# A change to a kernel

A Trainium2 kernel in raw Bass. Each change is traced through the code before it is run; then its result is given, and at the end why.

## The inputs

From the reference program:

~~~python
D_MODEL = 1024
BATCH = 1
SEQ = 256
DEPTH = 2
CTX_LEN = 256
GRID_W = 64
EPS = 1e-6
NA_HEADS = 8
NA_HEAD_DIM = 64
NA_WIDTH = NA_HEADS * NA_HEAD_DIM
NA_WIN_ROWS = 8
NA_WIN_COLS = 16
ROPE_THETA = 10000.0
ROT_HALF = NA_HEAD_DIM // 2
HG_HEADS = 4
HG_KEY_DIM = 128
HG_VAL_DIM = 128
HG_KEY_WIDTH = HG_HEADS * HG_KEY_DIM
HG_VAL_WIDTH = HG_HEADS * HG_VAL_DIM
HG_CHUNK = 64
GATE_FLOOR = 1e-30
IN_WIDTH = 3 * NA_WIDTH + 3 * HG_KEY_WIDTH + 2 * HG_VAL_WIDTH + 2 * D_MODEL
N_EXPERTS = 16
N_GROUPS = 4
EXPERTS_PER_GROUP = N_EXPERTS // N_GROUPS
TOP_K = 2
EXPERT_FF = 512
MASK_VALUE = -1e9
kernel_name = "hybrid_na_hgrn2_grouped_moe_dit"
_drawn_inputs = setup_inputs
def setup_inputs(seed: int = 0) -> dict:
    key = jax.random.key(seed)
    ks = jax.random.split(key, 24)
    D = D_MODEL
    def nrm(k, shape, scale):
        return jax.random.normal(k, shape, jnp.float32) * scale
    return {
        'x': nrm(ks[0], (BATCH, SEQ, D), 1.0),
        'c': nrm(ks[1], (BATCH, D), 1.0),
        'ctx': nrm(ks[2], (BATCH, CTX_LEN, D), 1.0),
        'c_ctx': nrm(ks[3], (D,), 1.0),
        'w_ada': nrm(ks[4], (DEPTH, D, 6 * D), 0.5 * D ** -0.5),
        'b_ada': nrm(ks[5], (DEPTH, 6 * D), 0.02),
        'norm1_g': 1.0 + nrm(ks[6], (DEPTH, D), 0.02),
        'w_in': nrm(ks[7], (DEPTH, D, IN_WIDTH), D ** -0.5),
        'na_rel_bias': nrm(ks[8], (DEPTH, NA_HEADS, 2 * NA_WIN_ROWS - 1, 2 * NA_WIN_COLS - 1), 0.1),
        'hg_lower_fwd': nrm(ks[9], (DEPTH, HG_KEY_WIDTH), 0.1),
        'hg_lower_bwd': nrm(ks[10], (DEPTH, HG_KEY_WIDTH), 0.1),
        'hg_norm_g': 1.0 + nrm(ks[11], (DEPTH, HG_VAL_DIM), 0.02),
        'w_na_o': nrm(ks[12], (DEPTH, NA_WIDTH, D), NA_WIDTH ** -0.5),
        'w_hg_o': nrm(ks[13], (DEPTH, HG_VAL_WIDTH, D), HG_VAL_WIDTH ** -0.5),
        'w_out': nrm(ks[14], (DEPTH, D, D), D ** -0.5),
        'norm2_g': 1.0 + nrm(ks[15], (DEPTH, D), 0.02),
        'w_router': nrm(ks[16], (D, N_EXPERTS), D ** -0.5),
        'router_bias': nrm(ks[17], (N_EXPERTS,), 0.01),
        'w_gate': nrm(ks[18], (DEPTH, N_EXPERTS, D, EXPERT_FF), D ** -0.5),
        'w_up': nrm(ks[19], (DEPTH, N_EXPERTS, D, EXPERT_FF), D ** -0.5),
        'w_down': nrm(ks[20], (DEPTH, N_EXPERTS, EXPERT_FF, D), EXPERT_FF ** -0.5),
        'final_g': 1.0 + nrm(ks[21], (D,), 0.02),
    }
def setup_inputs(seed=0):
    import zlib
    import numpy as np
    out = dict(_drawn_inputs(seed))
    spreads = {}
    factors = {'norm1_g': 3.862,
     'na_rel_bias': 6.673,
     'hg_lower_fwd': 5.843,
     'hg_lower_bwd': 8.0,
     'hg_norm_g': 4.19,
     'final_g': 7.61,
     'norm2_g': 3.032}
    for name, (base, spread) in spreads.items():
        noise = np.random.default_rng([zlib.crc32(name.encode()), seed]).standard_normal(out[name].shape)
        drawn = base * np.exp(spread * noise) if base else spread * noise
        out[name] = __import__('jax').numpy.asarray(drawn.astype(out[name].dtype))
    for name, factor in factors.items():
        out[name] = (out[name] * factor).astype(out[name].dtype)
    return out
~~~

## The kernel

This version passes the check below. Parts that the changes do not touch are left out, as marked.

~~~python
import numpy as np
import concourse.bass as bass
from concourse import mybir
from contextlib import ExitStack
D = 1024
SEG = 256
TOK = 2 * SEG
DEPTH = 2
P = 128
KT = D // P
GRID_W = 64
WIN_COLS = 16
NA_HEADS = 8
# ... lines 14 to 16 left out
N_EXPERTS = 16
N_GROUPS = 4
PER_GROUP = N_EXPERTS // N_GROUPS
FF = 512
SLOTS = 4
SLOT = 4096
# ... lines 23 to 28 stand in the diff
VEC_FINAL = VEC_N2 + DEPTH * KT
VEC_LOWER = VEC_FINAL + KT
VEC_HGAIN = VEC_LOWER + 2 * DEPTH * HG_HEADS
VEC_COND = VEC_HGAIN + DEPTH
# ... lines 33 to 42 stand in the diff
    def fixed(name, shape, dtype=f32, offset=None):
        size = int(np.prod(shape[1:])) * (1 if dtype == u8 else 4)
        where = at[0] if offset is None else offset
        if offset is None:
            at[0] += (size + 31) // 32 * 32
        return nc.alloc_sbuf_tensor_at(name, shape, dtype, offset=where)
    xT = fixed("xT", [P, KT, TOK])
    hT = fixed("hT", [P, KT, TOK])
    ring = fixed("ring", [P, SLOTS, SLOT])
    const = fixed("const", [P, C_N])
# ... lines 53 to 56 left out
    mod = fixed("mod", [P, DEPTH, 48, 2])
    gain1 = fixed("gain1", [P, DEPTH, KT, 2])
    gain2 = fixed("gain2", [P, DEPTH, KT, 2])
# ... lines 60 to 71 stand in the diff
    rot = const[:, C_ROT:C_ROT + P]
# ... lines 73 to 78 stand in the diff
    qh = fixed("qh", [P, 8, SEG], offset=A0)
    kf = fixed("kf", [P, 8, SEG], offset=A0 + 8 * KB)
    kb = fixed("kb", [P, 8, SEG], offset=A0 + 16 * KB)
# ... lines 82 to 89 left out
    C0 = B0 + 40 * KB
# ... lines 91 to 93 left out
    END = C0 + 16 * KB
# ... lines 95 to 102 left out
    ona = fixed("ona", [P, 4, TOK], offset=A0 + 24 * KB)
    pt = [fixed(f"pt{i}", [P, 4, SEG], offset=A0 + 32 * KB + 4 * KB * i) for i in range(2)]
    bias = fixed("bias", [P, NA_HEADS, 2, 4 * GRID_W], offset=B0 + 24 * KB)
# ... lines 106 to 129 stand in the diff
        bank = [ctx.enter_context(nc.psum_tensor(f"bank{i}", [P, 512], f32)) for i in range(8)]
        block = ctx.enter_context(nc.Block())
        loads = []
        def slot_of(key):
            return loads.index(key)
# ... lines 135 to 147 left out
        ready, reader, last_use, spent = {}, {}, {}, {}
        in_bank = [None] * 8
        counts = {}
        slot_spent = {}
        jobs = [0]
        def read_by(key):
            return sem[reader[key][0]], reader[key][1]
        def is_ready(key):
# ... lines 156 to 168 stand in the diff
                b = jobs[0] % 8
                jobs[0] += 1
                if in_bank[b] is not None:
                    pe.wait_ge(*read_by(in_bank[b]))
                in_bank[b] = key
                counts[who] = counts.get(who, 0) + 1
                ready[key] = (b, jobs[0])
                reader[key] = (who, counts[who])
                return bank[b]
            pe.wait_ge(sem["const_loaded"], 16)
            pe.wait_ge(sem["cond_ready"], 1)
            def ada_rows(l, s):
                pe.wait_ge(*full(("ada", l, s)))
                w = slot(("ada", l, s)).rearrange("p (k n) -> p k n", k=KT)
                o = open_bank(("ada", l, s), "ada_row")
# ... lines 184 to 190 stand in the diff
                n = (l * 12 + s) % 2
                for j in range(4):
                    mm = T.transpose(o[:, 2 * j:2 * j + 2], adarow[:, n, j * P:(j + 1) * P], ident[0:2, 0:2])
                mm.then_inc(sem["psum_ready"], 1)
# ... lines 195 to 199 left out
            def mean_square(key, count, lo):
                o = open_bank(key, "norm_std")
                for k in range(KT):
                    pe.wait_ge(sem["square_ready"], count * KT + k + 1)
                    mm = T.matmul(o[:, lo:TOK], ones, square[:, k % 2, lo:TOK], start=(k == 0), stop=(k == KT - 1))
                    if k < KT - 1:
                        mm.then_inc(sem["square_used"], 1)
                mm.then_inc(sem["psum_ready"], 1)
            def project(l, s, c, who, lo):
                w = slot(("in", l, s)).rearrange("p (k n) -> p k n", k=KT)
                o = open_bank(("in", l, s, c), who)
                for k in range(KT):
                    mm = T.matmul(o[:, lo:TOK], w[:, k, c * P:(c + 1) * P], hT[:, k, lo:TOK],
# ... lines 213 to 219 stand in the diff
                for k in range(KT):
# ... lines 221 to 227 stand in the diff
                if stop <= 10 * l + 1:
                    break
                lo = 0 if l == 0 else SEG
# ... lines 231 to 265 left out
                                mm.then_inc(sem["psum_ready"], 1)
# ... lines 267 to 274 left out
                            mm.then_inc(sem["psum_ready"], 1)
# ... lines 276 to 283 left out
                                mm.then_inc(sem["psum_ready"], 1)
# ... lines 285 to 302 left out
                    mm.then_inc(sem["psum_ready"], 1)
# ... lines 304 to 313 left out
                        .then_inc(sem["psum_ready"], 1)
# ... lines 315 to 321 left out
                for n in range(per + 4):
# ... lines 323 to 328 left out
                                 start=True, stop=True).then_inc(sem["psum_ready"], 1)
                    m = n - 2
                    if 0 <= m < per:
# ... lines 332 to 334 left out
                        for k in range(2 if q < 2 else 4):
                            mm = T.transpose(o[:, k * P:(k + 1) * P], probs[(before + m) % 3][:, k * P:(k + 1) * P], ident)
                        mm.then_inc(sem["psum_ready"], 1)
                    m = n - 4
                    if m >= 0 and m % 2 == 1:
# ... lines 340 to 344 left out
                        for k in range(nk):
                            mm = T.matmul(o[r:r + 64, 0:SEG], navv[:, k, h * 64:(h + 1) * 64],
                                          pt[(m // 2) % 2][:, k, :], start=(k == 0), stop=(k == nk - 1))
                        mm.then_inc(sem["psum_ready"], 1)
# ... lines 349 to 355 left out
                        .then_inc(sem["psum_ready"], 1)
                for br, (first, wo, src) in enumerate(((8, "nao", ona), (10, "hgo", oh))):
                    pe.wait_ge(*full((wo, l)))
                    if br == 0:
                        pe.wait_ge(*read_by(("PV", l, per // 2 - 1)))
# ... lines 361 to 363 left out
                    for d in range(KT):
                        if d % 4 == 0:
                            pe.wait_ge(*full(("in", l, first + d // 4)))
                        project(l, first + d // 4, d % 4, "gate_sig", lo)
                        o = open_bank(("y", l, br, d), "merged_ready")
                        for k in range(4):
# ... lines 370 to 376 stand in the diff
                    if d % 4 == 0:
                        pe.wait_ge(*full(key))
                    w = slot(key).rearrange("p (k n) -> p k n", k=KT)
                    o = open_bank(("out", l, d), "x_updated")
                    for k in range(KT):
                        mm = T.matmul(o[:, lo:TOK], w[:, k, (d % 4) * P:(d % 4 + 1) * P], merged[:, k, lo:TOK],
# ... lines 383 to 389 stand in the diff
                pe.wait_ge(sem["h_ready"], KT * (2 * l + 2))
                o = open_bank(("route", l), "route_done")
                for t in range(2 * (l > 0), 4):
                    for k in range(KT):
# ... lines 394 to 438 stand in the diff
        def _(sp):
            sp.dma_start(vec[:], A["vec"]).then_inc(sem["vec_loaded"], 16)
            sp.dma_start(const[:], A["const"]).then_inc(sem["const_loaded"], 16)
# ... lines 442 to 449 left out
            def fill(n):
                src, k = source(loads[n])
                sp.dma_start(ring[:, n % SLOTS, :].rearrange("p (k n) -> p k n", k=k), src)\
                    .then_inc(slot_full[n % SLOTS], 16)
            for n in range(SLOTS):
                fill(n)
            sp.dma_start(xT[:], A["xT"].rearrange("(k p) n -> p k n", p=P)).then_inc(sem["x_loaded"], 16)
            sp.dma_start(levmask_f[:], A["levmask"]).then_inc(sem["x_loaded"], 16)
            sp.dma_start(router[:], A["w_router"].rearrange("(k p) n -> p k n", p=P)).then_inc(sem["x_loaded"], 16)
            n = SLOTS
            for l in range(DEPTH):
                base = slot_of(("moe", l, 0, 0))
# ... lines 462 to 488 stand in the diff
                for i in range(SLOTS):
                    sp.wait_ge(slot_full[i], 16 * sum(1 for m in range(n) if m % SLOTS == i))
                sp.wait_ge(sem["x_loaded"], 48)
            if stop > 30:
                for k in range(KT):
                    sp.wait_ge(sem["h_ready"], KT * 4 + k + 1)
                    sp.dma_start(out[k * P:(k + 1) * P, :], hT[:, k, SEG:TOK]).then_inc(sem["out_stored"], 16)
                sp.wait_ge(sem["out_stored"], 16 * KT)
        @block.scalar
        def _(act):
            chained = [0]
            def link(ins):
                chained[0] += 1
                ins.then_inc(sem["act_chain"], 1)
                act.wait_ge(sem["act_chain"], chained[0])
# ... lines 504 to 514 left out
                S.activation(adarow[:, n % 2, :], result(("ada", l, s))[0:2, :], ACT.Copy).then_inc(sem["ada_row"], 1)
            def norm(key, count, lo, tail):
                for k in range(KT):
                    if k >= 2:
                        act.wait_ge(sem["square_used"], (KT - 1) * count + k - 1)
                    elif count:
                        act.wait_ge(*is_ready(prev_ms(key)))
                    if count == 0:
                        act.wait_ge(sem["x_loaded"], 48)
                    else:
                        act.wait_ge(*tail(k))
                    S.activation(square[:, k % 2, lo:TOK], xT[:, k, lo:TOK], ACT.Square)\
                        .then_inc(sem["square_ready"], 1)
                act.wait_ge(*is_ready(key))
                act.wait_ge(sem["epsv_ready"], 1)
                if count:
                    act.wait_ge(sem["normed_ready"], KT * count)
                S.activation(rstd[:, lo:TOK], result(key)[:, lo:TOK], ACT.Sqrt, scale=1.0 / D, bias=epsv[:, 0:1])\
                    .then_inc(sem["norm_std"], 1)
            def head_std(l, h, lo):
                act.wait_ge(*is_ready(("oms", l, h)))
# ... lines 536 to 541 left out
                        ("ms", 2, 0): ("ms", 1, 1)}[key]
            for l in range(DEPTH):
                if stop <= 10 * l + 1:
# ... lines 545 to 551 stand in the diff
                                 result(("in", l, 3, c))[:, lo:TOK], ACT.Silu).then_inc(sem["q_ready"], 1)
                for way, k_to in enumerate((kf, kb)):
                    if way == 1:
                        act.wait_ge(sem["log_out"], 2 * l + 1)
                    for c in range(4):
                        key = ("in", l, 4 + way, c)
                        act.wait_ge(*is_ready(key))
# ... lines 559 to 631 left out
                            .then_inc(sem["na_pt"], 1)
# ... lines 633 to 644 left out
                for n in range(16):
                    br, d = n // 8, n % 8
                    key = ("in", l, (8, 10)[br] + d // 4, d % 4)
                    act.wait_ge(*is_ready(key))
                    if n >= 2:
                        act.wait_ge(sem["merged_ready"], 16 * l + n - 1)
                    S.activation(gsig[:, n % 2, lo:TOK], result(key)[:, lo:TOK], ACT.Sigmoid)\
                        .then_inc(sem["gate_sig"], 1)
                if stop <= 10 * l + 5:
                    break
                norm(("ms", l, 1), 2 * l + 1, lo, lambda k: (sem["x_updated"], 8 * l + k + 1))
                act.wait_ge(*is_ready(("route", l)))
# ... lines 657 to 672 stand in the diff
                if stop <= 10 * l + 3:
                    break
                pool.wait_ge(sem["const_loaded"], 16)
                pool.wait_ge(sem["bias_loaded"], 16 * 32 * (l + 1))
                for h in range(NA_HEADS):
# ... lines 678 to 680 left out
                    wide = [P, 8, GRID_W]
                    G.tensor_tensor(b, back, wmul.unsqueeze(1).to_broadcast(wide), ALU.mult).then_inc(sem["pool_chain"], 1)
                    pool.wait_ge(sem["pool_chain"], 8 * l + h + 1)
                    G.tensor_tensor(b, b, wneg.unsqueeze(1).to_broadcast(wide), ALU.add).then_inc(sem["bias_ready"], 1)
        @block.vector
        def _(dve):
            chained = [0]
            def link(ins):
                chained[0] += 1
                ins.then_inc(sem["dve_chain"], 1)
                dve.wait_ge(sem["dve_chain"], chained[0])
# ... lines 692 to 720 left out
            def norm(count, lo, gain, shift):
                dve.wait_ge(sem["norm_std"], count + 1)
                link(V.reciprocal(rstd[:, lo:TOK], rstd[:, lo:TOK]))
                for k in range(KT):
                    V.tensor_tensor(normed[:, k % 2, lo:TOK], xT[:, k, lo:TOK], rstd[:, lo:TOK], ALU.mult)\
                     .then_inc(sem["normed_ready"], 1)
                    dve.wait_ge(sem["normed_ready"], KT * count + k + 1)
                    for sg in range(1 if lo else 0, 2):
                        a = slice(sg * SEG, (sg + 1) * SEG)
                        if shift is None:
                            op = V.tensor_scalar(hT[:, k, a], normed[:, k % 2, a], gain[:, k:k + 1], None, ALU.mult)
                        else:
                            op = V.tensor_scalar(hT[:, k, a], normed[:, k % 2, a], gain[:, k, 1 - sg:2 - sg],
                                                 shift[:, k, 1 - sg:2 - sg], ALU.mult, ALU.add)
                    op.then_inc(sem["h_ready"], 1)
            def add_scaled(key_bank, l, d, at_gate, lo):
                for sg in range(1 if lo else 0, 2):
                    a = slice(sg * SEG, (sg + 1) * SEG)
                    op = V.scalar_tensor_tensor(xT[:, d, a], key_bank[:, a], mod[:, l, at_gate + d, 1 - sg:2 - sg],
                                                xT[:, d, a], ALU.mult, ALU.add)
                return op
            for l in range(DEPTH):
# ... lines 743 to 806 left out
                        dve.wait_ge(sem["psum_ready"], spent[u - 2])
# ... lines 808 to 937 left out
                    dve.wait_ge(sem["gate_sig"], 16 * l + n + 1)
# ... lines 939 to 941 left out
                        V.tensor_tensor(to, gate, got, ALU.mult).then_inc(sem["merged_ready"], 1)
                    else:
                        link(V.tensor_tensor(gmul[:, n % 2, lo:TOK], gate, got, ALU.mult))
                        V.tensor_tensor(to, to, gmul[:, n % 2, lo:TOK], ALU.add).then_inc(sem["merged_ready"], 1)
# ... lines 946 to 951 left out
                t0 = 2 * l
                nt = 4 - t0
# ... lines 954 to 956 left out
                scores, biased, eq, cand, oh1, oh2, sel, m1, m2, mn, gs, ing = flat
# ... lines 958 to 965 left out
                dve.wait_ge(sem["route_done"], l + 1)
# ... lines 967 to 973 left out
                link(V.tensor_tensor(g4, m1[:, :, 0].rearrange("p (t g) -> p t g", g=4),
                                     m2[:, :, 0].rearrange("p (t g) -> p t g", g=4), ALU.add))
                first_max(g4, ing[:, 0:nt, :], m1[:, 0:nt, 1:2], nt)
# ... lines 977 to 1014 stand in the diff
    c = np.zeros((P, C_N), np.float32)
    c[:, C_IDENT:C_IDENT + P] = np.eye(P)
# ... lines 1017 to 1024 left out
    c[:, C_COS:C_COS + SEG] = np.repeat(np.tile(np.cos(ang).T, (2, 1)), 2, axis=0)
    c[:, C_SIN:C_SIN + SEG] = np.repeat(np.tile(np.sin(ang).T, (2, 1)), 2, axis=0)
    col = np.arange(P)[:, None] % GRID_W
# ... lines 1028 to 1033 stand in the diff
    s, t = np.arange(P)[:, None], np.arange(P)[None, :]
    for lev in range(LEVELS):
        h = 1 << lev
# ... lines 1037 to 1040 left out
def kernel(**inputs):
# ... lines 1042 to 1056 left out
        _np.broadcast_to(_np.arange(4, dtype=_np.float32), (P, 4)),
    ], axis=1)
    assert vec.shape == (P, VEC_N), vec.shape
    const, levmask = constants()
# ... lines 1061 to 1074 left out
~~~

## The check

Each version is built for the chip and then run in the instruction-level simulator with its race detector on. The run must end, and the outputs must be finite and agree with the reference within bounds. A version can fail by a data race, a semaphore race, a deadlock, NaN or inf, wrong values, a read of memory that it has not written, or a refusal by the build. The simulator fills memory that was never written with NaN and refuses most reads of bytes that still belong to an earlier tile. The race detector takes semaphore waits and drains, with what follows from them, as order. Queue order serves between TensorE's matmuls and transposes, except in the row-tile case below; on another engine it does not order a compute instruction's write after an earlier compute instruction's read, whatever the distance. It also counts as data races, when nothing orders them, two engines on one PSUM bank and 32-partition quadrant, reads included; two matmuls from different row tiles of one tiling mode into one bank and quadrant; and two Pool instructions in which different Q7 cores both read or both write the same 16 partitions, the cores being counted from each operand's start partition. A wait on an engine's compute instruction covers its earlier compute instructions. Most reads of SBUF or PSUM bytes last written under another tensor's name are refused, padding included.

## Change 1, to the kernel above

~~~diff
--- before.py
+++ after.py
@@ -23,6 +23,7 @@
 LEVELS = 7
 GATE_FLOOR = 1e-30
 MASKED = -1e30
+CAPACITY = 128
 VEC_BADA = 0
 VEC_N1 = VEC_BADA + DEPTH * 48
 VEC_N2 = VEC_N1 + DEPTH * KT
@@ -33,10 +34,10 @@
 VEC_RBIAS = VEC_COND + 2 * KT
 VEC_GIDX = VEC_RBIAS + N_EXPERTS
 VEC_N = VEC_GIDX + 4
-C_IDENT, C_ONES, C_ROT, C_COS, C_SIN, C_WMUL, C_WNEG = 0, 128, 256, 384, 640, 896, 960
-C_N = 1024
+C_IDENT, C_ONES, C_ROT, C_COS, C_SIN, C_WMUL, C_WNEG, C_IOTA, C_BEFORE = 0, 128, 256, 384, 640, 896, 960, 1024, 1152
+C_N = 1280
 def build(nc, A, out, stop=99):
-    f32, u8 = mybir.dt.float32, mybir.dt.uint8
+    f32, f32r, u8, i32 = mybir.dt.float32, mybir.dt.float32r, mybir.dt.uint8, mybir.dt.int32
     ALU, ACT, AX = mybir.AluOpType, mybir.ActivationFunctionType, mybir.AxisListType
     V, S, G, T = nc.vector, nc.scalar, nc.gpsimd, nc.tensor
     at = [(nc.sbuf_base + 31) // 32 * 32]
@@ -60,12 +61,13 @@
     lower = fixed("lower", [P, 2, DEPTH, HG_HEADS])
     upper = fixed("upper", [P, 2, DEPTH, HG_HEADS])
     lowtmp = fixed("lowtmp", [P, 8, 2, HG_HEADS])
-    credit = fixed("credit", [P, 2 * DEPTH])
+    place = fixed("place", [P, 4, N_EXPERTS + 1])
+    weight = fixed("weight", [P, 4, N_EXPERTS + 1])
+    chosen = fixed("chosen", [P, 4, N_EXPERTS])
+    slot_weight = fixed("slot_weight", [P, 2])
     epsv = fixed("epsv", [P, 1])
     adarow = fixed("adarow", [2, 2, 512])
-    square = fixed("square", [P, 2, TOK])
     rstd = fixed("rstd", [P, TOK])
-    normed = fixed("normed", [P, 2, TOK])
     narow = fixed("narow", [P, 3, 4])
     ident = const[:, C_IDENT:C_IDENT + P]
     ones = const[:, C_ONES:C_ONES + P]
@@ -73,6 +75,8 @@
     cos = const[:, C_COS:C_COS + SEG]
     sin = const[:, C_SIN:C_SIN + SEG]
     wmul = const[:, C_WMUL:C_WMUL + GRID_W]
+    iota = const[:, C_IOTA:C_IOTA + P]
+    later = const[:, C_BEFORE:C_BEFORE + P]
     wneg = const[:, C_WNEG:C_WNEG + GRID_W]
     A0 = at[0]
     KB = 1024
@@ -106,24 +110,36 @@
     levmask_f = fixed("levmask_f", [P, 2 * LEVELS, P], offset=A0)
     bias_skew = fixed("bias_skew", [P, NA_HEADS, 2, 4 * GRID_W], offset=B0)
     probs = [fixed(f"probs{i}", [P, TOK], offset=B0 + 16 * KB + 2 * KB * i) for i in range(3)]
+    square = fixed("square", [P, 2, TOK], offset=C0 + 8 * KB)
+    normed = fixed("normed", [P, 2, TOK], offset=C0 + 12 * KB)
     osq = fixed("osq", [P, 2, TOK], offset=C0)
     ors = fixed("ors", [P, 2, TOK], offset=C0 + 4 * KB)
     merged = fixed("merged", [P, KT, TOK], offset=B0)
     gsig = fixed("gsig", [P, 2, TOK], offset=C0 + 8 * KB)
     gmul = fixed("gmul", [P, 2, TOK], offset=C0 + 12 * KB)
-    combb = fixed("combb", [P, N_EXPERTS, TOK], offset=A0)
-    acts = fixed("acts", [P, 2, 4, TOK], offset=A0 + 32 * KB)
-    silu = fixed("silu", [P, 4, TOK], offset=A0 + 48 * KB)
-    R0 = A0 + 56 * KB
+    hrow_hi = fixed("hrow_hi", [P, 4, D], f32r, offset=A0)
+    hrow_lo = fixed("hrow_lo", [P, 4, D], f32r, offset=A0 + 16 * KB)
+    y_hi = fixed("y_hi", [P, 4, D], f32r, offset=A0 + 32 * KB)
+    y_lo = fixed("y_lo", [P, 4, D], f32r, offset=A0 + 48 * KB)
+    spread = fixed("spread", [P, 4, TOK], f32r, offset=A0 + 64 * KB)
+    picked = fixed("picked", [P, KT, P], offset=A0 + 72 * KB)
+    pick = fixed("pick", [P, 2, 4, P], f32r, offset=A0 + 76 * KB)
+    pickw = fixed("pickw", [P, 2, 4, P], offset=A0 + 80 * KB)
+    silu = fixed("silu", [P, FF], offset=A0 + 84 * KB)
+    acts = fixed("acts", [P, FF], offset=A0 + 86 * KB)
+    acts_t = fixed("acts_t", [P, 4, P], offset=A0 + 88 * KB)
+    unused = fixed("unused", [P, TOK], offset=A0 + 90 * KB)
+    R0 = A0 + 92 * KB
     rt = [fixed(f"rt{i}", [P, 4, N_GROUPS, PER_GROUP], offset=R0 + 256 * i) for i in range(12)]
-    combw = fixed("combw", [P, 4, N_EXPERTS, P], offset=R0 + 4 * KB)
-    assert R0 + 36 * KB + 256 <= END + 4 * KB
+    assert R0 + 3 * KB <= END
     names = """const_loaded vec_loaded x_loaded bias_loaded out_stored psum_ready cond_ready ada_row ada_mod
         epsv_ready gains_ready lower_ready square_ready square_used norm_std rstd_ready normed_ready h_ready q_ready
         sig_ready k_sig gates_ready log_in log_out v_ready naqk_ready rope_done decay_in decay_out fac_ready
         att_block oh_ready osq_ready hg_std og_ready hgate_ready nav_ready bias_ready na_z na_max na_p na_pn
-        na_pt na_o silu_scaled gate_sig merged_ready x_updated route_done comb_col comb_bcast silu_ready act_ready
-        down_done dve_chain act_chain pool_chain pool_ready""".split()
+        na_pt na_o gate_sig merged_ready x_updated route_done chosen_ready place_ready
+        hrow_hi_ready hrow_ready gathered pickw_turned gate_done up_done act_turned y_done scattered
+        pick_ready spread_ready act_ready y_lo_ready x_added pick_bare picked_ready slot_weight_ready silu_ready
+        acts_t_ready y_hi_ready dve_chain act_chain pool_chain pool_ready""".split()
     with ExitStack() as ctx:
         sem = {n: ctx.enter_context(nc.semaphore(n)) for n in names}
         slot_full = [ctx.enter_context(nc.semaphore(f"slot_full{i}")) for i in range(SLOTS)]
@@ -156,13 +172,21 @@
             return sem["psum_ready"], ready[key][1]
         def result(key):
             return bank[ready[key][0]]
+        scatter_bank = (0, 1, 5, 6, 7, 0, 1, 5)
         segs_of = {0: (0, 1), 1: (1,)}
-        def expert_spent(m):
-            return 16 * (m // 3) + (7, 8, 16)[m % 3]
-        def moe_down0(l):
-            return 8 * (N_EXPERTS + 1) * l + 8
-        def acts0(l):
-            return 4 * (N_EXPERTS + 1) * l + 4
+        signals = {"gathered": (2, 17), "pickw_turned": (1, 17), "gate_done": (1, 16), "up_done": (1, 16),
+                   "act_turned": (1, 16), "y_done": (2, 16), "scattered": (2, 16),
+                   "pick_ready": (1, 17), "spread_ready": (1, 16), "act_ready": (1, 16), "y_lo_ready": (2, 16),
+                   "x_added": (2, 16),
+                   "picked_ready": (2, 17), "slot_weight_ready": (1, 17), "silu_ready": (1, 16),
+                   "acts_t_ready": (1, 16), "y_hi_ready": (2, 16)}
+        credited_by = {"pe": ("gathered", "pickw_turned", "gate_done", "up_done", "act_turned", "y_done", "scattered"),
+                       "dve": ("pick_ready", "spread_ready", "act_ready", "y_lo_ready", "x_added"),
+                       "act": ("picked_ready", "slot_weight_ready", "silu_ready", "acts_t_ready", "y_hi_ready")}
+        def total(l, i, name, e, k):
+            per, runs = signals[name]
+            static = l * per * (runs + 4) + 4 * per + per * e + k
+            return sem[name], (static if i is None else i * (4 * per) + static)
         @block.tensor
         def _(pe):
             def open_bank(key, who):
@@ -184,7 +208,7 @@
                 for k in range(KT):
                     mm = T.matmul(o[0:2, :], cond[:, k, :], w[:, k, :], start=(k == 0), stop=(k == KT - 1))
                 mm.then_inc(sem["psum_ready"], 1)
-                slot_spent[slot_of(("ada", l, s))] = jobs[0]
+                slot_spent[slot_of(("ada", l, s))] = (sem["psum_ready"], jobs[0])
             def ada_turn(l, s):
                 o = open_bank(("adaT", l, s), "ada_mod")
                 pe.wait_ge(*read_by(("ada", l, s)))
@@ -213,7 +237,7 @@
                                   start=(k == 0), stop=(k == KT - 1))
                 mm.then_inc(sem["psum_ready"], 1)
                 if c == 3:
-                    slot_spent[slot_of(("in", l, s))] = jobs[0]
+                    slot_spent[slot_of(("in", l, s))] = (sem["psum_ready"], jobs[0])
             def project_rows(l, s, t, who):
                 w = slot(("in", l, s)).rearrange("p (k n) -> p k n", k=KT)
                 o = open_bank(("in", l, s, t), who)
@@ -221,7 +245,7 @@
                     mm = T.matmul(o[:, :], hT[:, k, t * P:(t + 1) * P], w[:, k, :], start=(k == 0), stop=(k == KT - 1))
                 mm.then_inc(sem["psum_ready"], 1)
                 if t == 3:
-                    slot_spent[slot_of(("in", l, s))] = jobs[0]
+                    slot_spent[slot_of(("in", l, s))] = (sem["psum_ready"], jobs[0])
             units_before = [0]
             rounds = {"norm": 0, "square_used": 0}
             for l in range(DEPTH):
@@ -370,7 +394,7 @@
                             mm = T.matmul(o[:, lo:TOK], w[:, k, d * P:(d + 1) * P], src[:, k, lo:TOK],
                                           start=(k == 0), stop=(k == 3))
                         mm.then_inc(sem["psum_ready"], 1)
-                    slot_spent[slot_of((wo, l))] = jobs[0]
+                    slot_spent[slot_of((wo, l))] = (sem["psum_ready"], jobs[0])
                 pe.wait_ge(sem["merged_ready"], 16 * (l + 1))
                 for d in range(KT):
                     key = ("out", l, d // 4)
@@ -383,7 +407,7 @@
                                       start=(k == 0), stop=(k == KT - 1))
                     mm.then_inc(sem["psum_ready"], 1)
                     if d % 4 == 3:
-                        slot_spent[slot_of(key)] = jobs[0]
+                        slot_spent[slot_of(key)] = (sem["psum_ready"], jobs[0])
                 if stop <= 10 * l + 5:
                     break
                 mean_square(("ms", l, 1), 2 * l + 1, lo)
@@ -394,45 +418,109 @@
                         mm = T.matmul(o[:, t * N_EXPERTS:(t + 1) * N_EXPERTS], hT[:, k, t * P:(t + 1) * P],
                                       router[:, k, :], start=(k == 0), stop=(k == KT - 1))
                 mm.then_inc(sem["psum_ready"], 1)
-                pe.wait_ge(sem["comb_col"], l + 1)
-                for e in range(N_EXPERTS):
-                    o = open_bank(("cb", l, e), "comb_bcast")
-                    for t in range(2 * (l > 0), 4):
-                        mm = T.matmul(o[:, t * P:(t + 1) * P], combw[:, t, e, :], ident, start=True, stop=True)
-                    mm.then_inc(sem["psum_ready"], 1)
+                for t in range(2 * (l > 0), 4):
+                    for half in range(2):
+                        o = open_bank(("rows", l, t, half), "hrow_ready")
+                        for j in range(4):
+                            mm = T.transpose(o[:, j * P:(j + 1) * P], hT[:, 4 * half + j, t * P:(t + 1) * P], ident)
+                        mm.then_inc(sem["psum_ready"], 1)
+                o = open_bank(("place", l), "place_ready")
+                pe.wait_ge(sem["chosen_ready"], l + 1)
+                for t in range(2 * (l > 0), 4):
+                    for s in range(2 * (l > 0), t + 1):
+                        mm = T.matmul(o[:, t * N_EXPERTS:(t + 1) * N_EXPERTS], later if s == t else ones,
+                                      chosen[:, s, :], start=(s == 2 * (l > 0)), stop=(s == t))
+                for t in range(2 * (l > 0), 4):
+                    mm = T.matmul(o[:, 4 * N_EXPERTS:5 * N_EXPERTS], ones, chosen[:, t, :],
+                                  start=(t == 2 * (l > 0)), stop=(t == 3))
+                mm.then_inc(sem["psum_ready"], 1)
                 for b in range(8):
                     pe.wait_ge(*read_by(in_bank[b]))
-                first = jobs[0]
+                for name in credited_by["pe"]:
+                    pe.sem_inc(sem[name], 4 * signals[name][0])
                 base = slot_of(("moe", l, 0, 0))
-                ready["moe", l] = first
+                tiles = list(range(2 * (l > 0), 4))
+                def gather(i, e, half):
+                    pe.wait_ge(*total(l, i, "pick_ready", e, 1))
+                    pe.wait_ge(*total(l, i, "picked_ready", e - 1, half + 1))
+                    o = bank[2 + half]
+                    for j in range(4):
+                        d = 4 * half + j
+                        for n, (t, rows) in enumerate([(t, rows) for t in tiles for rows in (hrow_hi, hrow_lo)]):
+                            mm = T.matmul(o[:, j * P:(j + 1) * P], rows[:, t, d * P:(d + 1) * P], pick[:, e % 2, t, :],
+                                          start=(n == 0), stop=(n == 2 * len(tiles) - 1))
+                    mm.then_inc(sem["gathered"], 1)
+                def turn_pick(i, e):
+                    pe.wait_ge(*total(l, i, "spread_ready", e - 1, 1))
+                    pe.wait_ge(*total(l, i, "slot_weight_ready", e - 1, 1))
+                    for t in tiles:
+                        mm = T.transpose(bank[4][:, t * P:(t + 1) * P], pickw[:, e % 2, t, :], ident)
+                    mm.then_inc(sem["pickw_turned"], 1)
+                if l == 0:
+                    pe.wait_ge(sem["hrow_ready"], 8)
+                else:
+                    pe.wait_ge(sem["hrow_ready"], 12)
+                for half in range(2):
+                    gather(None, 0, half)
+                turn_pick(None, 0)
                 with pe.Fori(0, N_EXPERTS // 4) as i:
                     for e in range(4):
-                        for f in range(4):
-                            for g in range(2):
-                                s = (base + 3 * e + g) % SLOTS
-                                if f == 0:
-                                    pe.wait_ge(slot_full[s], i * 48 + 16 * ((base + 3 * e + g) // SLOTS + 1))
-                                pe.wait_ge(sem["down_done"], i * 32 + (moe_down0(l) + 8 * e - 8 + 2 * f + g + 1))
-                                w = ring[:, s, :].rearrange("p (k n) -> p k n", k=KT)
-                                for k in range(KT):
-                                    mm = T.matmul(bank[2 * f + g][:, lo:TOK], w[:, k, f * P:(f + 1) * P],
-                                                  hT[:, k, lo:TOK], start=(k == 0), stop=(k == KT - 1))
-                                mm.then_inc(sem["psum_ready"], 1)
+                        for g, name in enumerate(("gate_done", "up_done")):
+                            s = (base + 3 * e + g) % SLOTS
+                            pe.wait_ge(slot_full[s], i * 48 + 16 * ((base + 3 * e + g) // SLOTS + 1))
+                            if e == 0:
+                                pe.wait_ge(*total(l, i, "x_added", -4, 6 + g))
+                            else:
+                                pe.wait_ge(*total(l, i, ("silu_ready", "act_ready")[g], e - 1, 1))
+                            if g == 0:
+                                pe.wait_ge(*total(l, i, "picked_ready", e, 2))
+                            w = ring[:, s, :].rearrange("p (k n) -> p k n", k=KT)
+                            for k in range(KT):
+                                mm = T.matmul(bank[g][:, :], picked[:, k, :], w[:, k, :], start=(k == 0), stop=(k == KT - 1))
+                            mm.then_inc(sem[name], 1)
+                        gather(i, e + 1, 0)
+                        pe.wait_ge(*total(l, i, "act_ready", e, 1))
+                        if e == 0:
+                            pe.wait_ge(*total(l, i, "x_added", -4, 8))
+                        else:
+                            pe.wait_ge(*total(l, i, "acts_t_ready", e - 1, 1))
+                        for j in range(4):
+                            mm = T.transpose(bank[5][:, j * P:(j + 1) * P], acts[:, j * P:(j + 1) * P], ident)
+                        mm.then_inc(sem["act_turned"], 1)
+                        gather(i, e + 1, 1)
+                        turn_pick(i, e + 1)
                         s = (base + 3 * e + 2) % SLOTS
                         pe.wait_ge(slot_full[s], i * 48 + 16 * ((base + 3 * e + 2) // SLOTS + 1))
-                        pe.wait_ge(sem["act_ready"], i * 16 + (acts0(l) + 4 * e + 4))
+                        pe.wait_ge(*total(l, i, "acts_t_ready", e, 1))
                         w = ring[:, s, :].rearrange("p (k n) -> p k n", k=4)
-                        for d in range(KT):
+                        for half in range(2):
+                            if e == 0:
+                                pe.wait_ge(*total(l, i, "x_added", -4, 4 + half))
+                            else:
+                                pe.wait_ge(*total(l, i, "y_hi_ready", e - 1, half + 1))
+                                pe.wait_ge(*total(l, i, "y_lo_ready", e - 1, half + 1))
                             for k in range(4):
-                                mm = T.matmul(bank[d][:, lo:TOK], w[:, k, d * P:(d + 1) * P],
-                                              acts[:, e % 2, k, lo:TOK], start=(k == 0), stop=(k == 3))
-                            mm.then_inc(sem["psum_ready"], 1)
-                jobs[0] += 16 * N_EXPERTS
+                                mm = T.matmul(bank[6 + half][:, :], acts_t[:, k, :], w[:, k, half * 512:(half + 1) * 512],
+                                              start=(k == 0), stop=(k == 3))
+                            mm.then_inc(sem["y_done"], 1)
+                    pe.wait_ge(*total(l, i, "y_hi_ready", 3, 2))
+                    pe.wait_ge(*total(l, i, "y_lo_ready", 3, 2))
+                    for d in range(KT):
+                        if d >= 5:
+                            pe.wait_ge(*total(l, i, "x_added", 0, d - 4))
+                        o = bank[scatter_bank[d]]
+                        for n, (e, y) in enumerate([(e, y) for e in range(4) for y in (y_hi, y_lo)]):
+                            mm = T.matmul(o[:, lo:TOK], y[:, e, d * P:(d + 1) * P], spread[:, e, lo:TOK],
+                                          start=(n == 0), stop=(n == 7))
+                        mm.then_inc(sem["scattered"], 1)
                 for m in range(3 * N_EXPERTS):
-                    slot_spent[base + m] = first + expert_spent(m)
+                    name, k = (("gate_done", 1), ("up_done", 1), ("y_done", 2))[m % 3]
+                    slot_spent[base + m] = total(l, None, name, m // 3, k)
                 for b in range(8):
-                    in_bank[b] = ("down", l, b)
-                    reader["down", l, b] = ("down_done", moe_down0(l) + 8 * N_EXPERTS - 7 + b)
+                    in_bank[b] = ("experts", l, b)
+                    name, e, k = ("x_added", 15, 2) if b in scatter_bank else \
+                        ("picked_ready", 16, 2) if b < 4 else ("slot_weight_ready", 16, 1)
+                    reader["experts", l, b] = (name, total(l, None, name, e, k)[1])
             if stop > 30:
                 mean_square(("ms", 2, 0), 4, SEG)
         @block.sync
@@ -462,27 +550,27 @@
                 while n < base:
                     if n - SLOTS not in slot_spent:
                         break
-                    sp.wait_ge(sem["psum_ready"], slot_spent[n - SLOTS])
+                    sp.wait_ge(*slot_spent[n - SLOTS])
                     fill(n)
                     n += 1
-                if n < base or ("moe", l) not in ready:
-                    break
-                first = ready["moe", l]
+                if n < base or ("place", l) not in ready:
+                    break
                 w = (A["w_gate"], A["w_up"], A["w_down"])
                 def fill_expert(m, src, k):
                     s = (base + m) % SLOTS
                     sp.dma_start(ring[:, s, :].rearrange("p (k n) -> p k n", k=k), src)\
                         .then_inc(slot_full[s], 16)
                 for m in range(SLOTS):
-                    sp.wait_ge(sem["psum_ready"], slot_spent[base + m - SLOTS])
+                    sp.wait_ge(*slot_spent[base + m - SLOTS])
                     fill_expert(m, w[m % 3][l, m // 3].rearrange("(k p) n -> p k n", p=P), (KT, KT, 4)[m % 3])
                 flat = [x.rearrange("l e (k p) n -> (l e) p k n", p=P) for x in w]
                 with sp.Fori(0, N_EXPERTS // 4 - 1) as i:
                     for m in range(SLOTS, SLOTS + 12):
-                        sp.wait_ge(sem["psum_ready"], i * 64 + (first + expert_spent(m - SLOTS)))
+                        name, k = (("gate_done", 1), ("up_done", 1), ("y_done", 2))[(m - SLOTS) % 3]
+                        sp.wait_ge(*total(l, i, name, (m - SLOTS) // 3, k))
                         fill_expert(m, flat[m % 3][i * 4 + (l * N_EXPERTS + m // 3), :, :, :], (KT, KT, 4)[m % 3])
                 for m in range(SLOTS + 36, 48):
-                    sp.wait_ge(sem["psum_ready"], first + 48 * 4 + expert_spent(m - SLOTS - 36))
+                    sp.wait_ge(*slot_spent[base + m - SLOTS])
                     fill_expert(m, w[m % 3][l, m // 3].rearrange("(k p) n -> p k n", p=P), (KT, KT, 4)[m % 3])
                 n = base + 48
             if stop <= 30:
@@ -545,7 +633,7 @@
                     break
                 lo = 0 if l == 0 else SEG
                 segs = segs_of[l]
-                norm(("ms", l, 0), 2 * l, 0, lambda k: (sem["down_done"], moe_down0(l - 1) + 8 * (N_EXPERTS - 1) + k + 1))
+                norm(("ms", l, 0), 2 * l, 0, lambda k: total(l - 1, None, "x_added", 12, k + 1))
                 for c in range(4):
                     act.wait_ge(*is_ready(("in", l, 3, c)))
                     S.activation(qh[:, 2 * c + segs[0]:2 * c + 2, :].rearrange("p s t -> p (s t)"),
@@ -657,16 +745,46 @@
                 S.activation(rt[0][:, 2 * l:4].rearrange("p t g e -> p (t g e)"),
                              result(("route", l))[:, 2 * l * N_EXPERTS:4 * N_EXPERTS], ACT.Sigmoid)\
                     .then_inc(sem["route_done"], 1)
-                first = ready["moe", l]
+                for t in range(2 * l, 4):
+                    for half in range(2):
+                        act.wait_ge(*is_ready(("rows", l, t, half)))
+                        S.activation(hrow_hi[:, t, half * 512:(half + 1) * 512], result(("rows", l, t, half))[:, :],
+                                     ACT.Copy).then_inc(sem["hrow_hi_ready"], 1)
+                for name in credited_by["act"]:
+                    act.sem_inc(sem[name], 4 * signals[name][0])
+                def keep_picked(i, e, half):
+                    act.wait_ge(*total(l, i, "gathered", e, half + 1))
+                    act.wait_ge(*total(l, i, "up_done", e - 1, 1))
+                    S.activation(picked[:, 4 * half:4 * half + 4, :].rearrange("p k c -> p (k c)"), bank[2 + half][:, :],
+                                 ACT.Copy).then_inc(sem["picked_ready"], 1)
+                def slot_weights(i, e):
+                    act.wait_ge(*total(l, i, "pickw_turned", e, 1))
+                    act.wait_ge(*total(l, i, "act_ready", e - 2, 1))
+                    act.wait_ge(*total(l, i, "slot_weight_ready", e - 1, 1))
+                    S.activation(unused[:, lo:TOK], bank[4][:, lo:TOK], ACT.Copy, accum_out=slot_weight[:, e % 2:e % 2 + 1])\
+                        .then_inc(sem["slot_weight_ready"], 1)
+                for half in range(2):
+                    keep_picked(None, 0, half)
+                slot_weights(None, 0)
                 with act.Fori(0, N_EXPERTS // 4) as i:
                     for e in range(4):
-                        for f in range(4):
-                            act.wait_ge(sem["psum_ready"], i * 64 + (first + 16 * e + 2 * f + 1))
-                            act.wait_ge(sem["act_ready"], i * 16 + (acts0(l) + 4 * e + f - 3))
-                            S.activation(silu[:, f, lo:TOK], bank[2 * f][:, lo:TOK], ACT.Silu)\
-                                .then_inc(sem["silu_ready"], 1)
+                        act.wait_ge(*total(l, i, "gate_done", e, 1))
+                        act.wait_ge(*total(l, i, "act_ready", e - 1, 1))
+                        S.activation(silu[:], bank[0][:, :], ACT.Silu).then_inc(sem["silu_ready"], 1)
+                        keep_picked(i, e + 1, 0)
+                        act.wait_ge(*total(l, i, "act_turned", e, 1))
+                        act.wait_ge(*total(l, i, "y_done", e - 1, 2))
+                        S.activation(acts_t[:].rearrange("p k c -> p (k c)"), bank[5][:, :], ACT.Copy)\
+                            .then_inc(sem["acts_t_ready"], 1)
+                        keep_picked(i, e + 1, 1)
+                        slot_weights(i, e + 1)
+                        for half in range(2):
+                            act.wait_ge(*total(l, i, "y_done", e, half + 1))
+                            act.wait_ge(*total(l, i, "scattered", -1, 2))
+                            S.activation(y_hi[:, e, half * 512:(half + 1) * 512], bank[6 + half][:, :], ACT.Copy)\
+                                .then_inc(sem["y_hi_ready"], 1)
             if stop > 30:
-                norm(("ms", 2, 0), 4, SEG, lambda k: (sem["down_done"], moe_down0(1) + 8 * (N_EXPERTS - 1) + k + 1))
+                norm(("ms", 2, 0), 4, SEG, lambda k: total(1, None, "x_added", 12, k + 1))
         @block.gpsimd
         def _(pool):
             for l in range(DEPTH):
@@ -977,38 +1095,67 @@
                 link(V.tensor_tensor(sel, oh1, oh2, ALU.add))
                 link(V.tensor_tensor(sel, sel, ing[:, 0:nt, :].rearrange("p t g -> p (t g)").unsqueeze(2)
                                      .to_broadcast(shape), ALU.mult))
+                hot = chosen[:, t0:4].rearrange("p t (g e) -> p (t g) e", e=PER_GROUP)
+                V.tensor_copy(hot, sel).then_inc(sem["chosen_ready"], 1)
                 link(V.tensor_tensor(sel, sel, scores, ALU.mult))
-                link(V.tensor_reduce(m2[:, 0:nt, 1:2], sel.rearrange("p (t g) e -> p t (g e)", g=4), AX.X, ALU.add))
+                wide = [P, nt, N_EXPERTS]
+                by_token = sel.rearrange("p (t g) e -> p t (g e)", g=4)
+                link(V.tensor_reduce(m2[:, 0:nt, 1:2], by_token, AX.X, ALU.add))
                 link(V.reciprocal(m2[:, 0:nt, 2:3], m2[:, 0:nt, 1:2]))
-                link(V.tensor_tensor(sel.rearrange("p (t g) e -> p t (g e)", g=4), sel.rearrange("p (t g) e -> p t (g e)", g=4),
-                                     m2[:, 0:nt, 2:3].to_broadcast([P, nt, N_EXPERTS]), ALU.mult))
-                for t in range(nt):
-                    op = V.tensor_copy(combw[:, t0 + t], sel[:, 4 * t:4 * t + 4, :].rearrange("p g e -> p (g e)")
-                                       .unsqueeze(2).to_broadcast([P, N_EXPERTS, P]))
-                op.then_inc(sem["comb_col"], 1)
-                V.memset(credit[:, 2 * l:2 * l + 1], 0.0).then_inc(sem["down_done"], 8)
-                V.memset(credit[:, 2 * l + 1:2 * l + 2], 0.0).then_inc(sem["act_ready"], 4)
-                for e in range(N_EXPERTS):
-                    dve.wait_ge(*is_ready(("cb", l, e)))
-                    V.tensor_copy(combb[:, e, lo:TOK], result(("cb", l, e))[:, lo:TOK]).then_inc(sem["comb_bcast"], 1)
-                dve.wait_ge(sem["comb_bcast"], N_EXPERTS * (l + 1))
-                first = ready["moe", l]
-                down0, a0 = moe_down0(l), acts0(l)
-                scaled0 = 64 * l
+                V.memset(weight[:, :, N_EXPERTS:N_EXPERTS + 1], 0.0)
+                V.memset(place[:, :, N_EXPERTS:N_EXPERTS + 1], -1.0)
+                link(V.tensor_tensor(weight[:, t0:4, 0:N_EXPERTS], by_token, m2[:, 0:nt, 2:3].to_broadcast(wide), ALU.mult))
+                for t in range(t0, 4):
+                    for half in range(2):
+                        dve.wait_ge(sem["hrow_hi_ready"], 8 * l + 2 * (t - t0) + half + 1)
+                        a = slice(half * 512, (half + 1) * 512)
+                        V.tensor_tensor(hrow_lo[:, t, a], result(("rows", l, t, half))[:, :], hrow_hi[:, t, a].bitcast(f32),
+                                        ALU.subtract).then_inc(sem["hrow_ready"], 1)
+                dve.wait_ge(*is_ready(("place", l)))
+                pl = place[:, t0:4, 0:N_EXPERTS]
+                link(V.scalar_tensor_tensor(pl, result(("place", l))[:, t0 * N_EXPERTS:4 * N_EXPERTS]
+                                            .rearrange("p (t e) -> p t e", e=N_EXPERTS), 1.0, chosen[:, t0:4, :],
+                                            ALU.add, ALU.mult))
+                V.tensor_scalar(pl, pl, -1.0, None, ALU.add).then_inc(sem["place_ready"], 1)
+                dve.wait_ge(sem["place_ready"], l + 1)
+                for name in credited_by["dve"]:
+                    dve.sem_inc(sem[name], 4 * signals[name][0])
+                def make_pick(i, e):
+                    dve.wait_ge(*total(l, i, "pickw_turned", e - 2, 1))
+                    at_e = e if i is None else i * 4 + e
+                    wide = [P, nt, P]
+                    hot = pick[:, e % 2, t0:4, :]
+                    V.tensor_tensor(hot, iota.unsqueeze(1).to_broadcast(wide),
+                                    place[:, t0:4, at_e].unsqueeze(2).to_broadcast(wide), ALU.is_equal)\
+                     .then_inc(sem["pick_bare"], 1)
+                    n = l * 17 + e + 1
+                    dve.wait_ge(sem["pick_bare"], n if i is None else i * 4 + n)
+                    V.tensor_tensor(pickw[:, e % 2, t0:4, :], hot.bitcast(f32),
+                                    weight[:, t0:4, at_e].unsqueeze(2).to_broadcast(wide), ALU.mult)\
+                     .then_inc(sem["pick_ready"], 1)
+                make_pick(None, 0)
                 with dve.Fori(0, N_EXPERTS // 4) as i:
                     for e in range(4):
-                        for f in range(4):
-                            dve.wait_ge(sem["silu_ready"], i * 16 + (64 * l + 4 * e + f + 1))
-                            V.tensor_tensor(silu[:, f, lo:TOK], silu[:, f, lo:TOK], combb[:, i * 4 + e, lo:TOK], ALU.mult)\
-                             .then_inc(sem["silu_scaled"], 1)
-                            dve.wait_ge(sem["silu_scaled"], i * 16 + (scaled0 + 4 * e + f + 1))
-                            dve.wait_ge(sem["psum_ready"], i * 64 + (first + 16 * e + 2 * f + 2))
-                            V.tensor_tensor(acts[:, e % 2, f, lo:TOK], silu[:, f, lo:TOK], bank[2 * f + 1][:, lo:TOK],
-                                            ALU.mult).then_inc(sem["act_ready"], 1)
-                        for d in range(KT):
-                            dve.wait_ge(sem["psum_ready"], i * 64 + (first + 16 * e + 8 + d + 1))
-                            dve.wait_ge(sem["down_done"], i * 32 + (down0 + 8 * e - 8 + d + 1))
-                            add_scaled(bank[d], l, d, 5 * KT, lo).then_inc(sem["down_done"], 1)
+                        make_pick(i, e + 1)
+                        dve.wait_ge(*total(l, i, "pickw_turned", e, 1))
+                        dve.wait_ge(*total(l, i, "scattered", -1, 2))
+                        V.tensor_scalar(spread[:, e, lo:TOK], bank[4][:, lo:TOK], 0.0, None, ALU.not_equal)\
+                         .then_inc(sem["spread_ready"], 1)
+                        dve.wait_ge(*total(l, i, "silu_ready", e, 1))
+                        dve.wait_ge(*total(l, i, "up_done", e, 1))
+                        dve.wait_ge(*total(l, i, "slot_weight_ready", e, 1))
+                        dve.wait_ge(*total(l, i, "act_turned", e - 1, 1))
+                        V.scalar_tensor_tensor(acts[:], bank[1][:, :], slot_weight[:, e % 2:e % 2 + 1], silu[:],
+                                               ALU.mult, ALU.mult).then_inc(sem["act_ready"], 1)
+                        for half in range(2):
+                            a = slice(half * 512, (half + 1) * 512)
+                            dve.wait_ge(*total(l, i, "y_hi_ready", e, half + 1))
+                            V.tensor_tensor(y_lo[:, e, a], bank[6 + half][:, :], y_hi[:, e, a].bitcast(f32),
+                                            ALU.subtract).then_inc(sem["y_lo_ready"], 1)
+                    for d in range(KT):
+                        dve.wait_ge(*total(l, i, "scattered", 0, d + 1))
+                        dve.wait_ge(*total(l, i, "x_added", -4, d + 1))
+                        add_scaled(bank[scatter_bank[d]], l, d, 5 * KT, lo).then_inc(sem["x_added"], 1)
             if stop > 30:
                 norm(4, SEG, vec[:, VEC_FINAL:VEC_FINAL + KT], None)
 def constants():
@@ -1028,6 +1175,8 @@
     kc = np.arange(GRID_W)[None, :]
     start = np.clip(col - WIN_COLS // 2, 0, GRID_W - WIN_COLS)
     inside = (kc >= start) & (kc < start + WIN_COLS)
+    c[:, C_IOTA:C_IOTA + P] = np.arange(P)
+    c[:, C_BEFORE:C_BEFORE + P] = np.triu(np.ones((P, P)), 1)
     c[:, C_WMUL:C_WMUL + GRID_W] = inside
     c[:, C_WNEG:C_WNEG + GRID_W] = np.where(inside, 0.0, MASKED)
     m = np.zeros((P, 2 * LEVELS, P), np.float32)
~~~

### Trace

1. Hunks in order.
- CAPACITY is added and is not used in the hunks. `const` grows to 1280 columns, and dtypes f32r and i32 are named.
- `credit` goes; `place`, `weight`, `chosen` and `slot_weight` arrive. `square` and `normed` move into the C0 area.
- The expert-phase buffers are relaid from A0 to R0 = A0+92 KB, and the semaphore names change.
- `signals` and `total` replace the count helpers; `slot_spent` now holds (semaphore, value) pairs.
- PE: row transposes, place counts, a compact gather, gate/up/down on 128 slots, and a scatter through banks 0, 1, 5, 6, 7.
- SP: refill waits move to the new signals. ACT: hi copies, `picked`, slot weights, silu, `acts_t`, `y_hi`.
- DVE: the router tail writes `chosen`, `weight` and `place`, then pick, spread, acts, `y_lo` and the x updates.
- Constants: iota and a strict upper triangle.

2. Space. Fixed buffers lose 4 KB for `square`, 4 KB for `normed` and 32 bytes for `credit`. They gain 1 KB of const, two of 272 bytes padded to 288, 256, and 32. That is a net shrink. The old assert already gave END >= A0+88 KB+256; the new one wants END >= A0+95 KB. `pt` ends at A0+40 KB; if B0 starts there, END is A0+96 KB. The definition of B0 is left out, so this stays open on an unseen line, with no sign against it.

3. Does the place arithmetic hold? `later` is triu(…, 1), so as stationary operand it gives out[t] the sum over s<t of chosen[s]. Earlier token tiles use `ones`. With chosen = 1 and count c, `(c + 1) * 1 - 1` is c; with chosen = 0 it is -1, which never equals an iota value. Layer 0 spreads 512 tokens times 2 over 16 experts, a mean of 64 against 128 slots. Layer 1 has a mean of 32. An overflow needs twice the mean; the printed input scales do not point to it, though nothing guards it.

4. PSUM groups. In `gather`, each j opens a group on its own 128 columns and closes it before the next. A start clears the bank's written-bits and not its data, as the Trainium skill's PSUM page states, so finished columns keep their values. `place` has the same shape. `bank[4]` is written at tiles 2 and 3 in layer 1 and read at lo = 256 to 512, all written.

5. Counts. `total` for pick_ready, layer 0: the credit is 4, and e=0, k=1 gives 5, met by `make_pick(None, 0)`. e=4 in trip i=0 gives 9; trip i=1 with e=0 gives 4+4+0+1 = 9, the same. The last, e=16, is 21, equal to per*(runs+4), where layer 1 starts. For x_added, per=2: trip 0 waits at e=-4, k=8, which is 8 + -8 + 8 = 8, the credit. Trip 3's last increment makes 40 = 2*20. These agree.

6. Could the pipeline block? PE `gather(i, e+1, 0)` needs pick e+1, which DVE makes before spread e, and picked e, which ACT has copied. `turn_pick(e+1)` needs spread e and slot_weight e, both before DVE's acts e or in ACT's preceding trip. Down-projection needs acts_t e, which follows act_turned e. No cycle shows. Scatter d=5 reuses bank 0 after x_added 1; DVE gives that after scattered 1.

7. New operands. `hrow_hi`, `hrow_lo`, `y_hi`, `y_lo`, `pick` and `spread` are declared f32r and written as f32r by ACT or DVE; both sides of their matmuls are f32r. `acts` reads one PSUM tensor, `bank[1]`, with silu in SBUF. Column 16 of `place` and `weight` is set to -1 and 0 before the phantom expert reads it.

8. Neighbours in the DVE router tail. The preceding `link(V.tensor_tensor(sel, sel, ing…, ALU.mult))` finishes `sel`. Then come:
`V.tensor_copy(hot, sel).then_inc(sem["chosen_ready"], 1)`
`link(V.tensor_tensor(sel, sel, scores, ALU.mult))`.
The first reads `sel`; the second overwrites the same `sel`. Is there a wait between them? The copy increments chosen_ready, and only PE waits on that, with `pe.wait_ge(sem["chosen_ready"], l + 1)`. The `link` around the second instruction waits after issuing it, so it orders later instructions only. The preceding link's wait comes before the copy.

9. Can queue order close it? The check says that, outside TensorE, queue order does not order a write after an earlier read, at whatever distance. The Trainium skill's VectorE page likewise says that its DRAIN between instructions is no data-visibility fence. Do the bytes really overlap? `hot` is a view of `chosen`, a separate fixed tensor; the overlap is the source. `sel` comes from `flat` and is one view in both lines: 16 groups by 4 in layer 0, 8 by 4 in layer 1. The copy reads every element and the multiply rewrites every element. The accesses are unordered in both layers, on every schedule.

10. Does the prior code show such a pair tolerated? In `norm`, tensor_scalar k reads `normed[:, k % 2]`, and the write at k+2 comes after the wait on normed_ready for k+1, which covers it. There the order is explicit. The old tail read `sel` into `combw` and did not rewrite it in that layer. So for `sel` the changed tail is the new case.

11. Other same-engine pairs. `make_pick(e)` rewrites pick slot e%2 after pickw_turned e-2, which follows pick_ready e-2. The bare pick is read after pick_bare: 1 for expert 0, and 4*3+4+1 = 17 for expert 16. ACT's `unused` is rewritten after slot_weight_ready e-1. The `weight` and `place` memsets in layer 1 sit behind link waits that cover layer 0's reads. These close.

12. Weighing. Counts, groups and operand types hold where printed; the overflow of 128 slots is only possible. The write to `sel` behind an unwaited read is certain and is met in layer 0, before any expert runs. The forecast is a data race reported on `sel`.

Verdict before the run: it fails with a data race (chance of passing: 6 in 100).

### Result

The version failed with a data race.

~~~text
PsumBankConflict: PSUM bank conflict (core 0): DVE READ(bank4) and the earlier Activation READ(bank4) both use PSUM bank 4, partitions 0-31, and nothing orders them: the earlier instruction is Activation instruction #258 and engine DVE is only synchronized with Activation instructions through #255.
Prior Instruction I-5252 : ACT Activation wait:S[slot_weight_ready]>=4 out=[dt.float32@unused_120_set:[[512, 128], [1, 512]], dt.float32@slot_weight_66_set:[[2, 128], [1, 1]]] in=[dt.float32@bank4_set:[[512, 128], [1, 512]], 0, 1, 0] func=ActivationFunctionType.Copy  update:S[slot_weight_ready]++1
Current Instruction I-7306 : DVE TensorScalarPtr wait:S[scattered]>=R[DVE_tmp_7303] out=[dt.float32r@spread_113_set:[[2048, 128], [1, 512]]] in=[dt.float32@bank4_set:[[512, 128], [1, 512]], 0] op0=AluOpType.not_equal reverse0=False op1=AluOpType.bypass reverse1=False apply_transpose=False is_tensor_scalar_addr=False is_scalar_tensor_tensor=False is_tensor_tensor_scan=False negate_second_output=False  update:S[spread_ready]++1
~~~

## Trying a fix

The message names two reads of `bank4`, unordered: the Activation Copy of `slot_weights` (#258, its wait is `slot_weight_ready` >= 4, the credit, so expert 0 of layer 0) and the DVE `not_equal` that writes `spread`. Both wait on `pickw_turned`; DVE waits on `slot_weight_ready` for e only later, before `acts`. For later experts in a layer the wait on `y_hi_ready` e-1 already covers `slot_weights(e)`; expert 0 has none. The new spread line of the change set it off. The repair needs Activation's read finished before DVE's read; moving the existing wait up supplies that, whereas an Activation wait on `spread_ready` would need new counts. Separately, steps 8 and 9 name an unwaited rewrite of `sel` after the copy to `chosen`; a wait on `chosen_ready` closes it.

~~~diff
--- before.py
+++ after.py
@@ -1098,4 +1098,5 @@
                 hot = chosen[:, t0:4].rearrange("p t (g e) -> p (t g) e", e=PER_GROUP)
                 V.tensor_copy(hot, sel).then_inc(sem["chosen_ready"], 1)
+                dve.wait_ge(sem["chosen_ready"], l + 1)
                 link(V.tensor_tensor(sel, sel, scores, ALU.mult))
                 wide = [P, nt, N_EXPERTS]
@@ -1139,4 +1140,5 @@
                         make_pick(i, e + 1)
                         dve.wait_ge(*total(l, i, "pickw_turned", e, 1))
+                        dve.wait_ge(*total(l, i, "slot_weight_ready", e, 1))
                         dve.wait_ge(*total(l, i, "scattered", -1, 2))
                         V.tensor_scalar(spread[:, e, lo:TOK], bank[4][:, lo:TOK], 0.0, None, ALU.not_equal)\
@@ -1144,5 +1146,4 @@
                         dve.wait_ge(*total(l, i, "silu_ready", e, 1))
                         dve.wait_ge(*total(l, i, "up_done", e, 1))
-                        dve.wait_ge(*total(l, i, "slot_weight_ready", e, 1))
                         dve.wait_ge(*total(l, i, "act_turned", e - 1, 1))
                         V.scalar_tensor_tensor(acts[:], bank[1][:, :], slot_weight[:, e % 2:e % 2 + 1], silu[:],
~~~

DVE now reads `bank4` only after Activation's copy of the same expert, and `turn_pick` still waits for both readers. `slot_weights(e)` needs `act_ready` only through e-1, by way of `act_turned`, so no cycle arises. `chosen_ready` reaches l + 1 by the copy itself, so that wait ends. No count or space changes. The remaining risk is a fault hidden behind this one, in left-out lines, in overlapping areas or in the expert capacity; the printed banks look ordered. Chance of passing: 80 in 100.

The patched version passed the check.

The pass confirms that the moved wait removes the bank 4 conflict in the simulator; the patched version was not run on a chip. It cures the fault; for expert 0 it gives up the overlap of DVE's `spread` read with Activation's work up to and including its `slot_weights` copy. This pass leaves the need of the `chosen_ready` wait unproven. "would need new counts" is false: `total` already counts `spread_ready`. Such a wait in `slot_weights` for every expert would deadlock from expert 1 on, since DVE's spread e follows `y_hi_ready` e-1, which ACT signals after `slot_weights(e)`. "The repair needs Activation's read finished before DVE's read" is also too strong: for expert 0 either reader could go first, so long as the two reads are ordered.

## Why change 1 failed

The stated check decides the case: two engines on one PSUM bank and 32-partition quadrant need an order, reads included. The Trainium skill's page on PSUM says the same of the hardware, which raises `PSUM_COLLISION` and mostly returns wrong data to colliding readers. A chip would be harmed whenever the reads overlap (not run). Before the change, each filling of an expert-phase bank had one reading engine, so no such pair arose.

The trace in hindsight. The trace forecast a data race but reached it by a wrong cause; bank 4's two readers were never paired. Step 4 treated `bank[4]` only for written columns, and step 6 looked only for cycles.

Step 12, "The forecast is a data race reported on `sel`", is false: the failing run reported a DVE instruction that comes after both `sel` lines. No printed line orders that pair, and why the failing run did not report it is not shown. The patched version adds a wait there, so its pass does not settle whether this check needed one, and neither run settles the chip.

The pass does settle for this check the doubts on space, which rested on the unprinted `B0`, and on 128 slots per expert.

To carry over. When a change lets two engines access the same PSUM bank and 32-partition quadrant, reads included, check that waits, direct or by way of other waits, put one access before the other: a wait placed after an engine's read does not order that read after the other engine's access.
